# A change to a kernel

A Trainium2 kernel in raw Bass. Each change is traced through the code before it is run; then its result is given, and at the end why.

## The inputs

From the reference program:

~~~python
D_MODEL = 1024
BATCH = 1
SEQ = 256
DEPTH = 2
N_EVEN = (DEPTH + 1) // 2
N_ODD = DEPTH // 2
D_FF = 2816
N_MOD = 9
EPS = 1e-6
ATT_HEADS = 4
ATT_QK_DIM = 64
ATT_V_DIM = 2 * ATT_QK_DIM
QK_COLS = ATT_HEADS * 2 * ATT_QK_DIM
ATT_WIDTH = ATT_HEADS * ATT_V_DIM
Q_BLOCK = 128
POOL_WINDOWS = (2, 4, 8, 16)
POOL_GROUPS = len(POOL_WINDOWS)
POOL_WIDTH = D_MODEL // 2
POOL_GROUP_DIM = POOL_WIDTH // POOL_GROUPS
AB_IN_WIDTH = 2 * QK_COLS + ATT_WIDTH + POOL_WIDTH
MIX_WIDTH = ATT_WIDTH + POOL_WIDTH
CONV_WIDTH = D_MODEL
CONV_K = 3
DN_HEADS = 4
DN_HEAD_DIM = 128
DN_KEY_DIM = DN_HEADS * DN_HEAD_DIM
DN_VAL_DIM = DN_HEADS * DN_HEAD_DIM
DN_CONV = 4
DN_CHUNK = 64
CV_CHANNELS = 512
CV_KERNEL = 31
MLA_HEADS = 4
MLA_Q_LORA = 384
MLA_KV_LORA = 256
MLA_NOPE = 128
MLA_ROPE = 64
MLA_V = 128
ATTN_BLOCK = 128
ROPE_THETA = 10000.0
N_BRANCHES = 3
DEEPNORM_ALPHA = (2 * DEPTH) ** 0.25
DEEPNORM_BETA = (8 * DEPTH) ** -0.25
NORM_EPS = 1e-5
D_IN = sum(IN_SIZES)
def setup_inputs(seed=0):
    out = dict(first_inputs(seed))
    for name, value in second_inputs(seed + 1).items():
        if name != "x":
            out[name + "_2"] = value
    return out
def setup_inputs(seed=0):
    import zlib
    import numpy as np
    out = dict(_drawn_inputs(seed))
    spreads = {}
    factors = {'qk_norm_g': 3.956,
     'lambda_q1': 8.0,
     'lambda_q2': 2.885,
     'subln_g': 2.708,
     'b_gate_2': 8.0,
     'dn_a_log_2': 4.011,
     'dn_dt_bias_2': 3.927,
     'dn_norm_w_2': 8.0,
     'cv_glu_b_2': 8.0,
     'cv_dw_b_2': 8.0,
     'cv_ln_g_2': 8.0,
     'cv_ln_b_2': 8.0,
     'cv_b_pw2_2': 8.0,
     'mla_q_norm_w_2': 8.0,
     'mla_w_uq_2': 2.761,
     'mla_kv_norm_w_2': 8.0}
    for name, (base, spread) in spreads.items():
        noise = np.random.default_rng([zlib.crc32(name.encode()), seed]).standard_normal(out[name].shape)
        drawn = base * np.exp(spread * noise) if base else spread * noise
        out[name] = jnp.asarray(drawn.astype(out[name].dtype))
    for name, factor in factors.items():
        out[name] = (out[name] * factor).astype(out[name].dtype)
    return out
~~~

## The kernel

This version passes the check below. Parts that the changes do not touch are left out, as marked.

~~~python
import math
from contextlib import ExitStack
import concourse.bass as bass
from concourse import mybir
F32 = mybir.dt.float32
F32R = mybir.dt.float32r
BF16 = mybir.dt.bfloat16
I32 = mybir.dt.int32
ALU = mybir.AluOpType
ACT = mybir.ActivationFunctionType
AX = mybir.AxisListType.X
ds = bass.ds
P = 128
T = 256
TT = T // P
D = 1024
KT = D // P
DFF = 2816
PAIRS = DFF // 256
RAW_RING, HI_RING = 5, 4
LEAD = 1
CH = 2048
HEADS = 4
# ... lines 24 to 30 left out
FFN_CH = 2 + 3 * (PAIRS - 1)
# ... lines 32 to 39 left out
EARLY = 4
# ... lines 41 to 45 left out
GATES = 3
MIX_MEM = 12288
def block_kernel(nc, a, out):
    keep = ExitStack()
    with keep:
        def sb(name, shape, dt=F32):
            return keep.enter_context(nc.sbuf_tensor(name, shape, dt))
        def sem(name):
            return keep.enter_context(nc.semaphore(name))
# ... lines 55 to 68 left out
        ident = sb("ident", [P, P])
        ones = sb("ones", [P, P])
# ... lines 71 to 108 left out
        def flat(t):
            names = " ".join(f"d{i}" for i in range(len(t.shape) - 1))
            return t[:].rearrange(f"p {names} -> p ({names})") if len(t.shape) > 2 else t[:]
# ... lines 112 to 120 left out
        ada_acc = carve(6, D)
        gate_row = carve(GATES, D)
        ada_raw = [flat(spare), flat(probs), flat(out_sb)] + [gate_row[:, i, :] for i in range(GATES)]
        inv_count = carve(4, T)
        pool_w = carve(4, P)
        vpad = carve(2, T + 2)
        a_rows = carve(P, parts=85)
        b_rows = carve(2, P, parts=72)
        a_cols = carve(85)
        b_cols = carve(2, 72)
        c_act = carve(KT)
        mod = carve(18, KT)
        norm_col = carve(6, KT)
# ... lines 134 to 157 left out
        xn = shaped(flat(diag), (TT, D))
# ... lines 159 to 195 left out
        par = flat(out_sb)
        rows1, rows2, rows3 = par[0:58, 576:704], par[0:48, 704:832], par[0:124, 832:960]
        kr_ab = weights[0:KR_AB, :]
        raw_d, d_hi, d_lo = flat(work), flat(y_hi), flat(y_lo)
        level_tmp = weights[:, 0:P]
        count_b = weights[:, P:P + 1].bitcast(I32)
        turns = shaped(mix_mem[:, 5 * D:5 * D + 4 * T], (4, T))
        pos_i, angle, turns_f, rope_k = turns[:, 0, :].bitcast(I32), turns[:, 1, :], turns[:, 2, :], turns[:, 3, :].bitcast(I32)
        ps = keep.enter_context(nc.psum_tensor("ps", [P, 8, 512], F32))
        landed = [sem(f"landed{i}") for i in range(RAW_RING)]
        hi_ready = sem("hi_ready")
        lo_ready = sem("lo_ready")
        chunk_used = sem("chunk_used")
# ... lines 209 to 214 stand in the diff
        gate_in = sem("gate_in")
        gate_mm = sem("gate_mm")
        gate_added = sem("gate_added")
# ... lines 218 to 226 left out
        c_ready = sem("c_ready")
# ... lines 228 to 234 left out
        w_ready = sem("w_ready")
        x_hi_ready = sem("x_hi_ready")
        x_lo_ready = sem("x_lo_ready")
# ... lines 238 to 241 left out
        gu_ready = sem("gu_ready")
# ... lines 243 to 247 left out
        lo_half = sem("lo_half")
# ... lines 249 to 332 left out
        A_FFN = (0, FFN_CH + A0_CH, 2 * FFN_CH + A0_CH, 3 * FFN_CH + A0_CH + A1_CH)
# ... lines 334 to 370 left out
        def landing(grp, u):
            if grp == 0:
                return u % ADA_SLOTS, u // ADA_SLOTS + 1
            if grp == 1:
                slot = (0, 1, 2, 6, 7)[u % 5]
                return slot, u // 5 + (4 if slot < 3 else 1)
            n = GROUPS[grp][2] - GROUPS[2][2] + u
            return n % 3, n // 3 + 14
# ... lines 379 to 390 left out
        def gu_bank(i, t):
            return EARLY if (i, t) == (1, 0) else t
# ... lines 393 to 400 left out
            return 7 + 3 * l + j
        def call_n(l, j):
# ... lines 403 to 408 stand in the diff
            return l * 11 + (22 + (0, 4, 7)[j] + 2 * t + b + 1)
        def mod_group(n):
            return (0, 1, 1, 2, 3, 3)[n]
# ... lines 412 to 425 left out
        @block.sync
        def _(sp):
# ... lines 428 to 434 stand in the diff
                n = src.shape[-1]
                dst = raw[s][:, 0:kt * n].rearrange("p (k n) -> p k n", k=kt)
                if kt > 1:
                    sp.dma_start(dst[:, kt // 2:kt, :], src[:, kt // 2:kt, :]).then_inc(landed[s], 16)
                    sp.dma_start(dst[:, 0:kt // 2, :], src[:, 0:kt // 2, :]).then_inc(landed[s], 16)
                else:
                    sp.dma_start(dst[:, :, 0:n // 2], src[:, :, 0:n // 2]).then_inc(landed[s], 16)
                    sp.dma_start(dst[:, :, n // 2:n], src[:, :, n // 2:n]).then_inc(landed[s], 16)
                at.n += 1
            def load_gu(wg, wu, start, half, wait=True):
                s = slot_free(wait)
                dst = raw[s][:].rearrange("p (k n) -> p k n", k=4)
                ks = slice(4 * half, 4 * half + 4)
                sp.dma_start(dst[:, :, 0:256], cols_of(wg, start)[:, ks, :]).then_inc(landed[s], 16)
                sp.dma_start(dst[:, :, 256:512], cols_of(wu, start)[:, ks, :]).then_inc(landed[s], 16)
                at.n += 1
            def cols_of(w, start, n=256):
# ... lines 452 to 470 stand in the diff
                dst = raw_d.rearrange("p (k n) -> p k n", k=2)
                sp.dma_start(dst[:, 0:1, :], src[:, 0:1, :]).then_inc(d_landed, 16)
                sp.dma_start(dst[:, 1:2, :], src[:, 1:2, :]).then_inc(d_landed, 16)
                if gains:
                    ln_gains(*gains)
                pair(PAIRS - 2)
            def ln_gains(l, j):
                for i, part in enumerate("gb"):
                    sp.dma_start(gain_shift[:, i, :], bc(a[f"ln{j + 1}_{part}_2"][l:l + 1, :], (P, D)))\
# ... lines 480 to 501 left out
            def load_kr_ab(w):
                s = slot_free(True)
                dst = raw[s][:, 0:KT * KR_AB].rearrange("p (k n) -> p k n", k=KT)
                sp.dma_start(dst[:, :, 0:64], cols_of(w, C_KR, 64)).then_inc(landed[s], 16)
                sp.dma_start(dst[:, :, 64:KR_AB], cols_of(w, C_AB, 8)).then_inc(landed[s], 16)
# ... lines 507 to 513 left out
                    (53, 77, a["conv_w"].rearrange("o j (t p) -> (o j t) p", p=P))]
            for lo_, hi_, src in rows:
                sp.dma_start(a_rows[lo_:hi_, :], src).then_inc(params_in, 16)
# ... lines 517 to 526 stand in the diff
            mix_a1()
            ffn_a(1, 1, 5)
            assert at.n == A_CHUNKS
            ffn_start(a["ffn1_w_gate_2"][0], a["ffn1_w_up_2"][0])
            for l in range(2):
                ffn_rest(lay("ffn1_w_gate_2", l), lay("ffn1_w_up_2", l), lay("ffn1_w_down_2", l), 3 * l + 6, (l, 0))
                w_in = lay("w_in_2", l)
                for half in range(2):
                    load(cols_of(w_in, C_GATE, 512)[:, 4 * half:4 * half + 4, :], 4)
                for j in range(8):
                    if j == 3:
                        load_kr_ab(w_in)
                    load(cols_of(w_in, 256 * j), KT)
# ... lines 540 to 552 left out
                sp.wait_ge(s_mm, l + 1)
# ... lines 554 to 559 left out
                sp.wait_ge(o_mm, l + 1)
# ... lines 561 to 566 left out
                sp.wait_ge(y_lo_ready, call_y(l, 4))
# ... lines 568 to 577 left out
            for t in range(TT):
                for half in range(2):
                    cols = slice(512 * half, 512 * half + 512)
                    sp.wait_ge(h_ready, at_half(border_b(1, 2), t, half))
                    sp.dma_start(out[0, t * P:(t + 1) * P, cols], xt[:, t, cols]).then_inc(stored, 16)
            sp.wait_ge(stored, 32 * TT)
        @block.gpsimd
        def _(pool):
# ... lines 586 to 592 left out
            def ada_unit(m, k, slot):
                l, m = divmod(m, 9)
                w = a["w_ada"][l].rearrange("(k p) n -> p k n", p=P)
                pool.dma_start(ada_raw[slot].rearrange("p (o n) -> p o n", o=1), w[:, k:k + 1, D * m:D * m + D])\
                    .then_inc(ada_landed[slot], 16)
# ... lines 598 to 606 left out
            g.memset(ident[:], 0.0)
# ... lines 608 to 612 left out
            select(ident[:], ALU.not_equal, 1.0, 0, [[-1, P]], 1)
            select(cmask, ALU.is_ge, NEG, 0, [[-1, P]], 1)
            select(half_sel[:, 0:1], ALU.is_ge, 0.0, QK_DIM - 1, [[0, 1]], -1)
            select(half_sel[:, 1:2], ALU.is_ge, 0.0, -QK_DIM, [[0, 1]], 1)
            pool.drain().then_inc(const_ready, 1)
# ... lines 618 to 624 stand in the diff
                for j in range(2):
                    pool.dma_start(qk_gain[64 * half:64 * half + 64, j:j + 1],
                                   a["qk_norm_g"][0, j, :].rearrange("(p o) -> p o", o=1)).then_inc(params2_in, 16)
# ... lines 628 to 632 left out
            def gate_bias(n, l, m):
                pool.dma_start(gate_row[:, n % GATES, :], bc(a["b_ada"][l:l + 1, D * m:D * m + D], (P, D)))\
                    .then_inc(gate_in, 16)
            def ada_group(grp):
                m0, width, unit0 = GROUPS[grp]
                pool.wait_ge(ada_used, unit0)
# ... lines 639 to 646 left out
                for u in range(KT * width):
                    if grp == 1 and u == 3:
                        pool.wait_ge(xt_done, at_half(0, 1, 1))
                    if u >= LANDINGS[grp]:
                        pool.wait_ge(ada_used, unit0 + u - LANDINGS[grp] + 1)
# ... lines 652 to 720 left out
            for l in range(2):
                pool.wait_ge(h_ready, at_half(3 * l + 6, 1, 1))
# ... lines 723 to 760 left out
        def _(pe):
            at = Place()
            def take(j=0):
                pe.wait_ge(lo_ready, at.n + j + 1)
                return (at.n + j) % HI_RING, (at.n + j) % RAW_RING
            def used(last):
                last.then_inc(chunk_used, 1)
                at.n += 1
            def split_mm(dst, wh, wl, vh, vl, start, stop_):
                pe.matmul(dst, wh, vh, start=start, stop=False, skip_group_check=True)
                pe.matmul(dst, wh, vl, start=False, stop=False, skip_group_check=True)
                return pe.matmul(dst, wl, vh, start=False, stop=stop_, skip_group_check=True)
            def cols_chunk(bank, vh, vl, kt=KT, n=256, waits=None, order=None, first=0, ms=None):
                s = take()
# ... lines 775 to 782 left out
                        last = split_mm(dst, h[:, k, m * P:m * P + P], lw[:, k, m * P:m * P + P],
                                        vh[:, first + k, :], vl[:, first + k, :], i == 0, i == kt - 1)
# ... lines 785 to 791 stand in the diff
                    for i in range(4):
                        k = 4 * half + i
                        last = pe.transpose(ps[:, 4 + 2 * t + half, i * P:i * P + P], src[:, t, k * P:k * P + P], ident[:])
                    last.then_inc(xt_done, 1)
            def gate_up(s, half, t, bank=None, ks=range(4)):
                dst = ps[:, t if bank is None else bank, :]
                h = w_hi[s[0]][:].rearrange("p (k n) -> p k n", k=4)
                lw = w_lo[s[1]][:].rearrange("p (k n) -> p k n", k=4)
                xs = slice(t * P, t * P + P)
                for i in ks:
                    k = 4 * half + i
                    last = split_mm(dst, x_hi[:, k, xs], x_lo[:, k, xs], h[:, i, :], lw[:, i, :],
                                    k == 0, k == KT - 1)
                return last
# ... lines 806 to 825 left out
            def turn_hid(tiles):
                for t in tiles:
                    for k in range(2):
                        at_ = (2 * t + k) * P
                        last = pe.transpose(ps[:, 2, at_:at_ + P], hid[:, at_:at_ + P], ident[:])
                last.then_inc(hid_turned, 1)
            def gate_sum(grp, n):
                j = gate_blocks(grp)[n // 2]
                if n == 0:
                    pe.wait_ge(ada_used, GROUPS[grp][2] + KT * len(gate_blocks(grp)))
                else:
                    pe.wait_ge(gate_added, gates_before(grp) + n)
                pe.matmul(ps[:, 3, :], ones[:], ada_acc[:, j, 512 * (n % 2):512 * (n % 2) + 512], start=True, stop=True)\
                    .then_inc(gate_mm, 1)
            def mod_cols(grp):
                n = 32 * len(col_blocks(grp))
                pe.wait_ge(gate_added, gates_before(grp + 1))
# ... lines 843 to 848 stand in the diff
                def gates(n):
                    if grp is not None and n < 2 * len(gate_blocks(grp)):
                        gate_sum(grp, n)
                def rows(s, half, bank, col):
                    h = w_hi[s[0]][:].rearrange("p (k n) -> p k n", k=4)
                    lw = w_lo[s[1]][:].rearrange("p (k n) -> p k n", k=4)
                    both = ps[:, bank, :].rearrange("p (a n) -> p a n", a=2)
                    for i in range(4):
                        k = 4 * half + i
                        pe.matmul(both, h[:, i, col:col + P], x_both[:, :, k, :], start=(k == 0), stop=False,
                                  skip_group_check=True)
                        last = pe.matmul(ps[:, bank, T:2 * T], lw[:, i, col:col + P], x_hi[:, k, :], start=False,
                                         stop=(k == KT - 1), skip_group_check=True)
                    return last
                def row_pair(i):
# ... lines 864 to 871 left out
                    if turned_before:
                        turn_hid((0, 1))
                        rows(s, 0, g1, P)
                        s2 = take(1)
                        rows(s2, 1, g0, 0)
                        rows(s2, 1, u0, T).then_inc(gu_ready, 1)
# ... lines 878 to 881 left out
                    else:
# ... lines 883 to 887 left out
                        rows(s, 1, u0, T).then_inc(gu_ready, 1)
# ... lines 889 to 894 left out
                def pair(i, with_gates=False):
# ... lines 896 to 902 left out
                    used(gate_up(s, 0, 1))
                    if with_gates:
                        gates(0)
                    if not by_rows(f, i - 1):
                        turn_hid((0, 1))
                    s = take()
                    gate_up(s, 1, 0).then_inc(gu_ready, 1)
                    used(gate_up(s, 1, 1))
                    if with_gates:
                        gates(1)
                    s = take()
                    pe.wait_ge(hid_lo_ready, f * 12 + i)
                    down(*rows_in(s), 0)
# ... lines 916 to 948 stand in the diff
                made(1, 0)
                used(down(*rows_in(s), 0, True))
                alike = PAIRS - 1 if grp is None else PAIRS - 2
                for i in range(2, alike):
                    pair(i)
                if grp is not None:
                    pair(PAIRS - 2, with_gates=True)
                n = PAIRS - 1
                sa = take()
                made(n - 1, 0)
                gate_up(sa, 0, 0)
                made(n - 1, 1)
                turn_hid((0, 1))
                sb_ = take(1)
                gate_up(sb_, 1, 0).then_inc(gu_ready, 1)
# ... lines 964 to 1007 left out
            def attention(item0, heads, score, v_tiles, first=None, fill=None, last_turn=None):
# ... lines 1009 to 1018 left out
                def turn(it):
# ... lines 1020 to 1038 left out
                for it in range(8):
                    if it == 7 and last_turn:
                        last_turn()
                    turn(it)
# ... lines 1043 to 1047 left out
            pe.wait_ge(const_ready, 1)
            pe.wait_ge(const_dve, 1)
            pe.wait_ge(params_in, 6 * 16)
# ... lines 1051 to 1068 stand in the diff
                lw = w_lo[s[1]][:].rearrange("p (k n) -> p k n", k=4)
                xs = slice(t * P, t * P + P)
                for i in parts:
# ... lines 1072 to 1075 left out
            def mix_a0():
                slots = [take()]
                x_ready(1, 0, 0)
                by_tokens(slots[0], 0, 0, 0)
                slots.append(take(1))
                x_ready(1, 0, 1)
# ... lines 1082 to 1086 left out
                pe.wait_ge(mod_ready, mod_group(1) + 1)
                pe.matmul(ps[:, 3, 400:402], ones[0:64, :], lam_prod[:], start=True, stop=True).then_inc(lam_mm, 1)
# ... lines 1089 to 1133 left out
                def pool_sums():
# ... lines 1135 to 1137 left out
                    for i in range(4):
                        dst = ps[:, 4 + i // 2, T * (i % 2):T * (i % 2) + T]
                        pe.matmul(dst, u_tok[:, 0, i * P:i * P + P], band0[:, i, :], start=True, stop=False,
                                  skip_group_check=True)
# ... lines 1142 to 1178 left out
                s1, s2 = out_slots[1], take(1)
# ... lines 1180 to 1182 left out
                s3 = take(2)
                out_rows(s3, (2, 3), 0, final=True).then_inc(acc_ready, 1)
# ... lines 1185 to 1190 left out
            def mix_a1():
                s0 = take()
                x_ready(4, 0, 0)
                by_tokens(s0, 0, 0, 0)
                s1 = take(1)
# ... lines 1196 to 1198 left out
                s2 = take(2)
# ... lines 1200 to 1205 left out
                s3 = take()
                by_tokens(s3, 4, 0, 1)
                used(by_tokens(s3, 4, 1, 3))
                def turn(j):
# ... lines 1210 to 1228 left out
                s0 = take()
# ... lines 1230 to 1249 left out
            def mix_b(l):
# ... lines 1251 to 1263 left out
                s0 = take()
                x_ready(c, 0, 0)
                by_tokens(s0, 0, 0, 3)
                s1 = take(1)
# ... lines 1268 to 1275 left out
                def gates_turned(pair):
                    for m in range(2):
                        for t in range(TT):
                            at_ = (2 * pair + m) * P
# ... lines 1280 to 1354 left out
                def solve_mm(s, bank, i, lhs, rhs, keep_sum):
                    at_ = (i % 4) * P
                    if s == 1:
                        return pe.matmul(ps[:, bank, at_:at_ + P], lhs[:, i, :], rhs[:, i, :], start=not keep_sum, stop=True,
                                         skip_group_check=True)
# ... lines 1360 to 1369 left out
                for h in range(2):
                    pe.matmul(ps[:, 2 + h, :], ident[:], emat[:, 4 * h:4 * h + 4, :], start=True, stop=True,
                              skip_group_check=True)
                pe.wait_ge(tok_done, l + 1)
                for h in range(2):
                    for i, cs in half(h):
                        last = pe.matmul(ps[:, 6 + h, cs], emat[:, i, :], ident[:], start=(i % 4 == 0), stop=True,
                                         skip_group_check=True)
# ... lines 1378 to 1499 left out
                def score(h, j, b, dst):
                    pe.matmul(dst, q_nope[:, h, P * b:P * b + P], k_nope[:, h, 0:P * (b + 1)], start=True, stop=False,
                              skip_group_check=True)
                    pe.matmul(dst, q_rope[:, h // 2, P * b:P * b + P], k_halves[:, h % 2, 0:P * (b + 1)], start=False, stop=False,
                              skip_group_check=True)
# ... lines 1505 to 1544 left out
            for l in range(2):
                def turn_params():
# ... lines 1547 to 1549 left out
                    pe.transpose(ps[:, 3, 128:176], rows2[:], ident[0:48, 0:48]).then_inc(lay_turned, 1)
# ... lines 1551 to 1553 left out
                ffn(l * 2 + 5, border_b(l, 1), xt, xt, last=l == 1)
        @block.scalar
        def _(act):
# ... lines 1557 to 1559 left out
            def convert():
                chunk_here()
                round_of(slice(0, chunk_cols(at.n))).then_inc(hi_ready, 1)
                at.n += 1
# ... lines 1564 to 1570 stand in the diff
                chunk_here()
                round_of(slice(0, chunk_cols(at.n) // 2))
            def second_half():
                n = chunk_cols(at.n)
                round_of(slice(n // 2, n)).then_inc(hi_ready, 1)
                at.n += 1
            def ahead(n):
                while at.n < min(n + lead[0], ALL_CHUNKS):
                    convert()
            def chunk_done(n):
                act.wait_ge(chunk_used, n + 1)
            def squared(c, t):
                dst = flat(spare) if (c, t) == (2, 0) else x_work[:, t, :]
                for half in range(2):
                    if c:
                        act.wait_ge(x_new, at_half(c - 1, t, half))
                    cols = slice(512 * half, 512 * half + 512)
                    f(dst[:, cols], xt[:, t, cols], ACT.Square, scale=1.0 / math.sqrt(D),
                      accum_out=sq_sum[:, t, half:half + 1]).then_inc(squares, 1)
            def normed(c, t):
                act.wait_ge(rstd_ready, 2 * c + t + 1)
                for half in range(2):
                    cols = slice(512 * half, 512 * half + 512)
# ... lines 1594 to 1602 stand in the diff
                        last = f(x_fm[:, t, k, :], turned_x(t, half)[:, i, :], ACT.Identity,
                                 bias=mod[:, 3 * c, k:k + 1], scale=norm_col[:, c, k:k + 1])
                    last.then_inc(w_ready, 1)
            def rounded_x(c, t):
                for half in range(2):
                    act.wait_ge(xt_done, at_half(c, t, half))
                    f(x_hi[:, 4 * half:4 * half + 4, t * P:t * P + P], turned_x(t, half), ACT.Copy).then_inc(x_hi_ready, 1)
            def ffn(f_no, b, back, front=None, back_next=None):
                def row_copies(i, t):
                    ts = slice(t * T, t * T + T)
                    g_bank, u_bank = row_banks(t)
                    if t == 0:
                        act.wait_ge(gu_ready, f_no * PAIRS + (i + 1))
                        act.wait_ge(hid_made, f_no * (2 * PAIRS) + 2 * i)
                        act.wait_ge(hid_lo_ready, f_no * 12 + i)
# ... lines 1618 to 1620 left out
                    f(hid[:, ts], ps[:, u_bank, 0:T], ACT.Copy).then_inc(row_copied, 1)
                def silu(i, t, n):
                    if by_rows(f_no, i):
# ... lines 1624 to 1626 left out
                        act.wait_ge(gate_summed, 2 * row_pairs(f_no, i) + (t + 1))
                        f(silu_g[:, t * T:t * T + T], silu_g[:, t * T:t * T + T], ACT.Silu).then_inc(gate_read, 1)
                        return
                    if t == 0:
                        act.wait_ge(gu_ready, f_no * PAIRS + (i + 1))
# ... lines 1632 to 1634 left out
                def hid_rounded(count, tiles):
                    if by_rows(f_no, count - 1):
                        act.wait_ge(hid_made, f_no * (2 * PAIRS) + 2 * count)
# ... lines 1638 to 1641 left out
                    act.wait_ge(hid_turned, turns(f_no, count))
# ... lines 1643 to 1669 left out
                act.wait_ge(d_landed, f_no * 32 + 32)
# ... lines 1671 to 1691 left out
            f(c_act[:], a_cols[:, 77:85], ACT.Silu).then_inc(c_ready, 1)
# ... lines 1693 to 1718 left out
            def y_round(count0, made, src, pair):
                act.wait_ge(y_made, made)
                f(y_hi[:, 2 * pair:2 * pair + 2, :], src[:, 2 * pair:2 * pair + 2, :], ACT.Copy)\
                    .then_inc(y_hi_ready, 1)
            def mix_a0(b):
# ... lines 1724 to 1729 left out
                for j in range(4):
                    ahead(b + j + 6)
                    chunk_done(b + j + 3)
                    src = ps[:, j % 2, :].rearrange("p (k n) -> p k n", k=2)
                    f(qk[:, 2 * j:2 * j + 2, :], src, ACT.Copy)
                    f(work[:, 2 * j:2 * j + 2, :], src, ACT.Square).then_inc(evac, 1)
# ... lines 1736 to 1740 left out
                def pool_out(i):
                    act.wait_ge(pool_mm, i // 2 + 1)
                    src = pooled_at(i)
                    col = a_cols[:, 49 + i:50 + i]
                    f(work[:, 4 + i, :], src, ACT.Copy, scale=col)
                    return f(y_hi[:, 4 + i, :], src, ACT.Copy, scale=col)
                def heads_out(t):
                    act.wait_ge(at_out, 4 * t + 4)
                    src = ps[:, t, :].rearrange("p (h n) -> p h n", h=HEADS)
                    f(heads_by_half[:, t, :, :], src, ACT.Copy)
                    f(work[:, 0:4, t * P:t * P + P], src, ACT.Square).then_inc(hd_sq, 1)
                def heads_round(t):
                    act.wait_ge(y_made, t + 1)
                    ts = slice(t * P, t * P + P)
                    f(y_hi[:, 0:4, ts], work[:, 0:4, ts], ACT.Copy).then_inc(y_hi_ready, 1)
# ... lines 1756 to 1784 left out
                    ahead(n + 5)
                    y_round(4, 2 + j + 1, work, j)
            def norm_front(c):
# ... lines 1788 to 1794 stand in the diff
                ahead(e + 4)
                squared(c, 0)
                first_half()
                normed(c, 0)
                second_half()
                modulated(c, 0)
# ... lines 1801 to 1804 left out
            for t in range(TT):
                squared(0, t)
# ... lines 1807 to 1814 stand in the diff
            mixer_end(A_MIX[0] + 8, 2)
            a_ffn(1, 2)
            a_ffn(2, 3)
            modulated(4, 1)
# ... lines 1819 to 1822 left out
            def mix_b(l):
# ... lines 1824 to 1837 left out
                def gate_out(g):
# ... lines 1839 to 1845 left out
                    src = ps[:, 3 if g % 2 == 0 else 7, :] if br == 2 else bank(g)
# ... lines 1847 to 1967 left out
                for i in range(2):
                    src = ps[:, i, :].rearrange("p (k n) -> p k n", k=2)
                    f(work[:, 4 + 2 * i:6 + 2 * i, :], src, ACT.Copy)
                    f(y_hi[:, 4 + 2 * i:6 + 2 * i, :], src, ACT.Copy).then_inc(y_hi_ready, 1)
# ... lines 1972 to 1993 left out
        def _(dve):
# ... lines 1995 to 1997 left out
            def convert():
                dve.wait_ge(hi_ready, at.n + 1)
                rest_of(slice(0, chunk_cols(at.n))).then_inc(lo_ready, 1)
# ... lines 2001 to 2005 left out
            def first_half(told=False):
                if at.n < ALL_CHUNKS:
                    dve.wait_ge(hi_ready, at.n + 1)
                    last = rest_of(slice(0, chunk_cols(at.n) // 2))
                    if told:
                        last.then_inc(lo_half, 1)
            def second_half():
# ... lines 2013 to 2015 left out
                rest_of(slice(n // 2, n)).then_inc(lo_ready, 1)
                at.n += 1
            def ahead(n):
                while at.n < min(n + lead[0], ALL_CHUNKS):
                    convert()
            def chunk_done(n):
                dve.wait_ge(chunk_used, n + 1)
# ... lines 2023 to 2032 left out
            def mean_scales():
                v.scalar_tensor_tensor(out=rstd[:, 2:4], in0=small[:, 2:4], scalar=-1.0, in1=rstd[:, 0:2],
# ... lines 2035 to 2041 stand in the diff
                lo_of(x_lo[:, ks, ts], x_fm[:, t, ks, :], x_hi[:, ks, ts]).then_inc(x_lo_ready, 1)
            def x_lo_a(c, t, halves=(0, 1)):
                for half in halves:
                    x_hi_half(c, t, half)
                    dve.drain()
                    x_lo_half(t, half)
            def x_lo_b(c, t):
                ts = slice(t * P, t * P + P)
                for half in range(2):
                    ks = slice(4 * half, 4 * half + 4)
                    dve.wait_ge(x_hi_ready, at_half(c - 6, t, half))
                    lo_of(x_lo[:, ks, ts], ps[:, 4 + 2 * t + half, :].rearrange("p (k n) -> p k n", k=4), x_hi[:, ks, ts])\
                        .then_inc(x_lo_ready, 1)
# ... lines 2055 to 2064 left out
            def square_moment(c, t):
                dve.wait_ge(squares, at_half(c, t, 1))
                v.tensor_scalar(n_moment[:, t:t + 1], sq_sum[:, t, 0:1], sq_sum[:, t, 1:2], A_EPS, ALU.add, ALU.add)\
                    .then_inc(moments, 1)
# ... lines 2069 to 2094 left out
            def ada_unit(grp, u):
                j, k = ordered_blocks(grp)[u // KT], u % KT
                slot, turn = landing(grp, u)
                dve.wait_ge(ada_landed[slot], turn * 16)
                ck = c_act[:, k:k + 1]
                if k == 0:
                    v.tensor_scalar(ada_acc[:, j, :], ada_raw[slot], ck, None, ALU.mult).then_inc(ada_used, 1)
                else:
                    v.scalar_tensor_tensor(out=ada_acc[:, j, :], in0=ada_raw[slot], scalar=ck,
                                           in1=ada_acc[:, j, :], op0=ALU.mult, op1=ALU.add).then_inc(ada_used, 1)
# ... lines 2105 to 2133 left out
            def mod_finish(grp):
# ... lines 2135 to 2149 left out
                dve.drain().then_inc(mod_ready, 1)
            def ffn(f_no, b, back, border, grp=None, params=None):
                def row_sums(i, t):
                    ts = slice(t * T, t * T + T)
                    g_bank, u_bank = row_banks(t)
                    dve.wait_ge(row_copied, 2 * row_pairs(f_no, i) + (t + 1))
                    v.tensor_tensor(silu_g[:, ts], silu_g[:, ts], ps[:, g_bank, T:2 * T], ALU.add).then_inc(gate_summed, 1)
                    v.tensor_tensor(hid[:, ts], hid[:, ts], ps[:, u_bank, T:2 * T], ALU.add)
                def row_made(i, t):
                    ts = slice(t * T, t * T + T)
                    dve.wait_ge(gate_read, f_no * (2 * PAIRS) + (i * 2 + (t + 1)))
# ... lines 2161 to 2163 left out
                def made(i, t):
                    if by_rows(f_no, i):
                        if t == 0:
                            row_sums(i, 0)
                            row_sums(i, 1)
                            row_made(i, 0)
                        else:
                            row_made(i, 1)
                        return
                    if by_rows(f_no, i - 1):
                        dve.drain()
                    dve.wait_ge(gate_read, f_no * (2 * PAIRS) + (i * 2 + (t + 1)))
                    ts = slice(t * T, t * T + T)
                    v.scalar_tensor_tensor(out=hid[:, ts], in0=silu_g[:, ts], scalar=0.5, in1=ps[:, gu_bank(i, t), T:2 * T],
                                           op0=ALU.mult, op1=ALU.mult).then_inc(hid_made, 1)
                def hid_rest(count, tiles):
                    dve.wait_ge(hid_hi_ready, f_no * 12 + count)
# ... lines 2181 to 2228 left out
                else:
# ... lines 2230 to 2232 left out
                    late = 2 if grp == 1 else 0
# ... lines 2234 to 2243 left out
                dve.wait_ge(d_hi_ready, f_no + 1)
# ... lines 2245 to 2307 left out
            v.memset(ones[:], 1.0)
            v.memset(vpad[:], 0.0)
            dve.drain().then_inc(const_dve, 1)
            dve.wait_ge(rows_turned, 1)
            v.tensor_copy(a_cols[:], ps[:, 0, 0:85])
            v.tensor_copy(b_cols[:, 0, :], ps[:, 0, 128:200])
# ... lines 2314 to 2334 stand in the diff
                v.tensor_copy(cmask_b[:], cmask)
                v.tensor_copy(count_f, count_i[:])
# ... lines 2337 to 2345 left out
                v.tensor_scalar(sub_gain[:], a_cols[:, 48:49], 1.0 - LAM_INIT, None, ALU.mult)
# ... lines 2347 to 2375 left out
            def mixer_end(e, c, rows=None, rest=None):
# ... lines 2377 to 2383 left out
                x_lo_a(c, 0, (0,))
                def products(half):
                    if half:
                        x_lo_a(c, 0, (1,))
# ... lines 2388 to 2391 left out
                border_rest(c)
            def a_ffn(f_no, c, grp):
# ... lines 2394 to 2400 stand in the diff
                def root_spread(call):
                    head_scales(call, 4 + call, 16, 1.0 / QK_DIM, A_EPS)
# ... lines 2403 to 2432 left out
                def heads_rest(t):
                    ts = slice(t * P, t * P + P)
                    dve.wait_ge(y_hi_ready, t + 3)
                    lo_of(y_lo[:, 0:4, ts], work[:, 0:4, ts], y_hi[:, 0:4, ts]).then_inc(y_lo_ready, 1)
# ... lines 2437 to 2474 left out
            def mix_a1(b):
                ahead(b + 5)
                for j in range(4):
# ... lines 2478 to 2484 left out
                    for tap in range(3):
                        for i in range(2):
                            t = 2 * j + i
                            col = a_cols[:, 53 + 8 * tap + t:54 + 8 * tap + t]
# ... lines 2489 to 2512 left out
            def mix_b(l):
# ... lines 2514 to 2636 left out
                v.tensor_tensor(emat[:], bmat[:], bc(ident[:].unsqueeze(1), (P, 8, P)), ALU.add).then_inc(e_first, 1)
# ... lines 2638 to 2641 left out
                for c in range(2):
                    col = gl[:, 8, 4:8] if c == 0 else gl[:, 7, 0:4]
# ... lines 2644 to 2752 left out
                for m in range(KT):
                    src = ps[:, (7, 3, 4, 5)[m // 2], T * (m % 2):T * (m % 2) + T]
# ... lines 2755 to 2791 left out
            for l in range(2):
# ... lines 2793 to 2799 left out
                def ln_border(l, j):
                    def border(made, rest, n):
                        ahead(n + 1)
                        centred_x(call_n(l, j), 0, lambda half: dve.wait_ge(acc_ready, acc_count_b(l, j, 0, half)), made)
# ... lines 2804 to 2839 left out
~~~

## The check

Each version is built for the chip and then run in the instruction-level simulator with its race detector on. The run must end, and the outputs must be finite and agree with the reference within bounds. A version can fail by a data race, a semaphore race, a deadlock, NaN or inf, wrong values, a read of memory that it has not written, or a refusal by the build. The simulator fills memory that was never written with NaN and refuses most reads of bytes that still belong to an earlier tile.

## Change 1, to the kernel above

~~~diff
--- before.py
+++ after.py
@@ -209,6 +209,7 @@
         ada_landed = [sem(f"ada_landed{i}") for i in range(ADA_PLACES)]
         ada_used = sem("ada_used")
         cols_summed = sem("cols_summed")
+        first_half_mod = sem("first_half_mod")
         ada_reduced = sem("ada_reduced")
         mod_cols_mm = sem("mod_cols_mm")
         mod_ready = sem("mod_ready")
@@ -403,6 +404,11 @@
             return 6 + 3 * l + j
         def at_half(c, t, half):
             return 4 * c + (2 * t + half + 1)
+        def x_at(c, t, half):
+            return 2 * half + t + 1 if c == 0 else at_half(c, t, half)
+        ADA_BY_DVE = 12
+        def freed(n):
+            return 3 if n == 1 else n + 1
         def acc_count(c, t, b):
             return (0, 0, 4, 7, 11, 15, 18)[c] + (2 * t + b + 1)
         def acc_count_b(l, j, t, b):
@@ -428,7 +434,7 @@
             at = Place()
             def slot_free(wait):
                 if wait and at.n >= RAW_RING:
-                    sp.wait_ge(chunk_used, at.n - RAW_RING + 1)
+                    sp.wait_ge(chunk_used, freed(at.n - RAW_RING))
                 return at.raw_slot()
             def load(src, kt, wait=True):
                 s = slot_free(wait)
@@ -452,19 +458,20 @@
                 return w.rearrange("(k p) n -> p k n", p=P)[:, :, start:start + n]
             def rows_of(w, i):
                 return w.rearrange("(f k p) n -> p f k n", p=P, k=2)[:, i, :, :]
-            def ffn_start(wg, wu, late=False):
-                if late:
-                    sp.wait_ge(ada_used, 10)
+            def ffn_start(wg, wu):
                 load_gu(wg, wu, 0, 0)
-                if late:
-                    sp.wait_ge(ada_used, 16)
                 load_gu(wg, wu, 0, 1)
             def ffn_rest(wg, wu, wd, c, gains=None):
                 def pair(i):
                     load_gu(wg, wu, i * 256 + 256, 0)
                     load_gu(wg, wu, i * 256 + 256, 1)
                     load(rows_of(wd, i), 2)
-                for i in range(PAIRS - 2):
+                if c == 0:
+                    for n, (start, half) in ((3, (0, 0)), (8, (256, 0)), (11, (0, 1)), (12, (256, 1))):
+                        sp.wait_ge(ada_used, n)
+                        load_gu(wg, wu, start, half)
+                    load(rows_of(wd, 0), 2)
+                for i in range(1 if c == 0 else 0, PAIRS - 2):
                     pair(i)
                 sp.wait_ge(x_lo_ready, at_half(c, 1, 1))
                 src = rows_of(wd, PAIRS - 1)
@@ -517,10 +524,11 @@
             sp.dma_start(b_rows[:, :, :], a["b_ada"].rearrange("l (r p) -> r l p", p=P)).then_inc(params_in, 16)
             for t in range(TT):
                 sp.dma_start(xt[:, t, :], a["x"][0, t * P:(t + 1) * P, :]).then_inc(x_in, 16)
-            def ffn_a(l, i, c, late=False):
-                ffn_start(a["ffn_wg"][l, i], a["ffn_wu"][l, i], late)
+            def ffn_a(l, i, c):
+                if c:
+                    ffn_start(a["ffn_wg"][l, i], a["ffn_wu"][l, i])
                 ffn_rest(a["ffn_wg"][l, i], a["ffn_wu"][l, i], a["ffn_wd"][l, i], c)
-            ffn_a(0, 0, 0, True)
+            ffn_a(0, 0, 0)
             mix_a0()
             ffn_a(0, 1, 2)
             ffn_a(1, 0, 3)
@@ -618,7 +626,10 @@
             for u in range(2 * KT):
                 if u >= ADA_SLOTS:
                     pool.wait_ge(ada_used, u - ADA_SLOTS + 1)
-                ada_unit(u // KT, u % KT, landing(0, u)[0])
+                slot, half, k = landing(0, u)[0], u // KT, u % KT
+                both = a["w_ada"][0].rearrange("(k p) n -> p k n", p=P)[:, k, 0:2 * D].rearrange("p (m n) -> p m n", m=2)
+                pool.dma_start(ada_raw[slot].rearrange("p (m n) -> p m n", m=2), both[:, :, 512 * half:512 * half + 512])\
+                    .then_inc(ada_landed[slot], 16)
                 if u == 10:
                     norm_power(0)
             for half in range(2):
@@ -785,7 +796,7 @@
                 if not ms or ms[-1] == n // P - 1:
                     used(last)
             def x_ready(c, t, half):
-                pe.wait_ge(x_lo_ready, at_half(c, t, half))
+                pe.wait_ge(x_lo_ready, x_at(c, t, half))
             def turn_x(c, t, src):
                 for half in range(2):
                     pe.wait_ge(h_ready, at_half(c, t, half))
@@ -843,6 +854,34 @@
                 pe.wait_ge(ada_reduced, grp)
                 pe.matmul(ps[:, 3, 0:n], quads[:], ada_red[:, 0:n // 32, :], start=True, stop=True)\
                     .then_inc(mod_cols_mm, 1)
+            def entry(f, c, src, made):
+                s0 = take()
+                x_ready(c, 0, 0)
+                gate_up(s0, 0, 0)
+                s1 = take(1)
+                x_ready(c, 0, 1)
+                gate_up(s1, 1, 0).then_inc(gu_ready, 1)
+                turn_x(c, 1, src)
+                if f > 4:
+                    s2 = (at.n + 2) % HI_RING, (at.n + 2) % RAW_RING
+                    pe.wait_ge(lo_half, f - 4)
+                    gate_up(s2, 0, 0, EARLY, (0, 1))
+                    pe.wait_ge(lo_ready, at.n + 3)
+                    gate_up(s2, 0, 0, EARLY, (2, 3))
+                else:
+                    s2 = take(2)
+                    gate_up(s2, 0, 0, EARLY)
+                x_ready(c, 1, 0)
+                used(gate_up(s0, 0, 1))
+                x_ready(c, 1, 1)
+                used(gate_up(s1, 1, 1))
+                s3 = take(1)
+                gate_up(s3, 1, 0, EARLY).then_inc(gu_ready, 1)
+                made(0, 0)
+                made(0, 1)
+                turn_hid((0, 1))
+                used(gate_up(s2, 0, 1))
+                used(gate_up(s3, 1, 1))
             def ffn(f, c, src, src_next, grp=None, params=None, last=False):
                 def made(i, t):
                     pe.wait_ge(hid_made, f * (2 * PAIRS) + (i * 2 + (t + 1)))
@@ -916,33 +955,33 @@
                     used(down(*rows_in(s), 1))
                     if with_gates:
                         gates(2)
-                s0 = take()
-                x_ready(c, 0, 0)
-                gate_up(s0, 0, 0)
-                s1 = take(1)
-                x_ready(c, 0, 1)
-                gate_up(s1, 1, 0).then_inc(gu_ready, 1)
-                turn_x(c, 1, src)
-                if f > 4:
-                    s2 = (at.n + 2) % HI_RING, (at.n + 2) % RAW_RING
-                    pe.wait_ge(lo_half, f - 4)
-                    gate_up(s2, 0, 0, EARLY, (0, 1))
-                    pe.wait_ge(lo_ready, at.n + 3)
-                    gate_up(s2, 0, 0, EARLY, (2, 3))
+                if f == 0:
+                    s0 = take()
+                    x_ready(0, 0, 0)
+                    gate_up(s0, 0, 0)
+                    first_unit(13)
+                    x_ready(0, 1, 0)
+                    used(gate_up(s0, 0, 1))
+                    first_unit(14)
+                    first_unit(15)
+                    first_sums(1)
+                    s2 = take()
+                    gate_up(s2, 0, 0, EARLY)
+                    s1 = take(1)
+                    x_ready(0, 0, 1)
+                    gate_up(s1, 1, 0).then_inc(gu_ready, 1)
+                    x_ready(0, 1, 1)
+                    gate_up(s1, 1, 1).then_inc(chunk_used, 1)
+                    s3 = take(2)
+                    gate_up(s3, 1, 0, EARLY).then_inc(gu_ready, 1)
+                    made(0, 0)
+                    made(0, 1)
+                    turn_hid((0, 1))
+                    gate_up(s2, 0, 1).then_inc(chunk_used, 1)
+                    gate_up(s3, 1, 1).then_inc(chunk_used, 1)
+                    at.n += 3
                 else:
-                    s2 = take(2)
-                    gate_up(s2, 0, 0, EARLY)
-                x_ready(c, 1, 0)
-                used(gate_up(s0, 0, 1))
-                x_ready(c, 1, 1)
-                used(gate_up(s1, 1, 1))
-                s3 = take(1)
-                gate_up(s3, 1, 0, EARLY).then_inc(gu_ready, 1)
-                made(0, 0)
-                made(0, 1)
-                turn_hid((0, 1))
-                used(gate_up(s2, 0, 1))
-                used(gate_up(s3, 1, 1))
+                    entry(f, c, src, made)
                 s = take()
                 pe.wait_ge(hid_lo_ready, f * 12 + 1)
                 down(*rows_in(s), 1, True)
@@ -1051,18 +1090,33 @@
             pe.transpose(ps[:, 0, 0:85], a_rows[:], ident[0:85, 0:85])
             pe.transpose(ps[:, 0, 128:200], b_rows[:, 0, :], ident[0:72, 0:72])
             pe.transpose(ps[:, 0, 256:328], b_rows[:, 1, :], ident[0:72, 0:72]).then_inc(rows_turned, 1)
-            def first_sums(m):
-                pe.wait_ge(ada_used, KT * m + KT)
-                for t in range(KT):
-                    last = pe.matmul(ps[:, 2, KT * m + t:KT * m + t + 1], ada_acc[:, m, t * P:t * P + P], ones[:, 0:1],
-                                     start=(m == 0 and t == 0), stop=True, skip_group_check=True)
+            def first_sums(half):
+                pe.wait_ge(ada_used, KT if half == 0 else ADA_BY_DVE)
+                for m in range(2):
+                    for t in range(4):
+                        col = KT * m + 4 * half + t
+                        at_ = 512 * m + t * P
+                        last = pe.matmul(ps[:, 2 + half, col:col + 1], ada_acc[:, half, at_:at_ + P], ones[:, 0:1],
+                                         start=(half == 0 and m == 0 and t == 0), stop=True, skip_group_check=True)
                 last.then_inc(cols_summed, 1)
+            def first_unit(u):
+                slot, turn = landing(0, u)
+                k = u % KT
+                pe.wait_ge(ada_landed[slot], turn * 16)
+                for m in range(2):
+                    for t in range(4):
+                        col = KT * m + 4 + t
+                        at_ = 512 * m + t * P
+                        last = pe.matmul(ps[:, 3, col:col + 1], ada_raw[slot][:, at_:at_ + P], c_act[:, k:k + 1],
+                                         start=(u == ADA_BY_DVE and m == 0 and t == 0), stop=False, skip_group_check=True)
+                if u == 15:
+                    pe.wait_ge(ada_used, ADA_BY_DVE)
+                    last.then_inc(ada_used, 16 - ADA_BY_DVE)
+            pe.wait_ge(c_ready, 1)
             first_sums(0)
             turn_x(0, 0, xn)
-            pe.wait_ge(ada_used, KT + 4)
-            for _ in range(6):
-                pe.matmul(ps[:, 3, :], ident[:], flat(vpad)[:, 0:512], start=True, stop=True)
-            first_sums(1)
+            turn_x(0, 1, xn)
+            first_unit(12)
             ffn(0, 0, xn, xn, 1)
             def by_tokens(s, first_k, t, bank, parts=range(4)):
                 h = w_hi[s[0]][:].rearrange("p (k n) -> p k n", k=4)
@@ -1564,7 +1618,7 @@
             def chunk_here():
                 act.wait_ge(landed[at.raw_slot()], 32 * (at.n // RAW_RING + 1))
                 if at.n >= HI_RING:
-                    act.wait_ge(chunk_used, at.n - HI_RING + 1)
+                    act.wait_ge(chunk_used, freed(at.n - HI_RING))
             def round_of(cols):
                 return f(w_hi[at.hi_slot()][:, cols], raw[at.raw_slot()][:, cols], ACT.Copy)
             def first_half():
@@ -1594,9 +1648,12 @@
                     f(xn[:, t, cols], xt[:, t, cols], ACT.Copy, scale=n_rstd[:, t:t + 1]).then_inc(h_ready, 1)
             def turned_x(t, half):
                 return ps[:, 4 + 2 * t + half, :].rearrange("p (k n) -> p k n", k=4)
-            def modulated(c, t):
-                act.wait_ge(mod_ready, mod_group(c) + 1)
-                for half in range(2):
+            def modulated(c, t, halves=(0, 1)):
+                if halves == (0,):
+                    act.wait_ge(first_half_mod, 1)
+                else:
+                    act.wait_ge(mod_ready, mod_group(c) + 1)
+                for half in halves:
                     act.wait_ge(xt_done, at_half(c, t, half))
                     for i in range(4):
                         k = 4 * half + i
@@ -1788,7 +1845,8 @@
                 return lambda t: squared(c, t), lambda t: normed(c, t)
             def a_ffn(f_no, c):
                 if c < 5:
-                    ffn(f_no, A_FFN[f_no], lambda: modulated(c, 1), norm_front(c + 1), lambda: modulated(c + 1, 0))
+                    ffn(f_no, A_FFN[f_no], (lambda: modulated(c, 1)) if c else (lambda: None), norm_front(c + 1),
+                        lambda: modulated(c + 1, 0))
                 else:
                     ffn(f_no, A_FFN[f_no], lambda: modulated(c, 1), None, lambda: rounded_x(c + 1, 0))
             def mixer_end(e, c):
@@ -1807,8 +1865,12 @@
             normed(0, 0)
             normed(0, 1)
             ahead(1)
-            modulated(0, 0)
+            modulated(0, 0, (0,))
+            modulated(0, 1, (0,))
             ahead(2)
+            modulated(0, 0, (1,))
+            ahead(3)
+            modulated(0, 1, (1,))
             a_ffn(0, 0)
             modulated(1, 1)
             mix_a0(A_MIX[0])
@@ -2035,7 +2097,7 @@
                                        op0=ALU.mult, op1=ALU.mult).then_inc(hd_scale, 1)
             def x_hi_half(c, t, half):
                 ks, ts = slice(4 * half, 4 * half + 4), slice(t * P, t * P + P)
-                dve.wait_ge(w_ready, at_half(c, t, half))
+                dve.wait_ge(w_ready, x_at(c, t, half))
                 v.tensor_copy(x_hi[:, ks, ts], x_fm[:, t, ks, :])
             def x_lo_half(t, half):
                 ks, ts = slice(4 * half, 4 * half + 4), slice(t * P, t * P + P)
@@ -2314,21 +2376,33 @@
             v.tensor_copy(b_cols[:, 1, :], ps[:, 0, 256:328])
             dve.drain().then_inc(cols_ready, 1)
             dve.wait_ge(c_ready, 1)
-            for u in range(2 * KT):
-                ada_unit(0, u)
+            def first_steps(units):
+                for u in units:
+                    ada_unit(0, u)
+                    dve.drain()
+                    if u in (3, 4):
+                        square_moment(0, u - 3)
+            def first_cols(half):
+                ts = slice(4 * half, 4 * half + 4)
+                dve.wait_ge(cols_summed, half + 1)
+                v.tensor_tensor(mod[:, 0:2, ts], ps[:, 2 + half, 0:2 * KT].rearrange("p (m t) -> p m t", m=2)[:, :, ts],
+                                b_cols[:, 0, 0:2 * KT].rearrange("p (m t) -> p m t", m=2)[:, :, ts], ALU.add)
                 dve.drain()
-                if u in (3, 4):
-                    square_moment(0, u - 3)
-            dve.wait_ge(cols_summed, 2)
-            v.tensor_tensor(mod[:, 0:2, :].rearrange("p m t -> p (m t)"), ps[:, 2, 0:2 * KT], b_cols[:, 0, 0:2 * KT],
-                            ALU.add)
-            dve.drain()
-            v.scalar_tensor_tensor(out=norm_col[:, 0, :], in0=mod[:, 1, :], scalar=1.0, in1=a_cols[:, 0:8],
-                                   op0=ALU.add, op1=ALU.mult)
-            dve.drain().then_inc(mod_ready, 1)
+                v.scalar_tensor_tensor(out=norm_col[:, 0, ts], in0=mod[:, 1, ts], scalar=1.0, in1=a_cols[:, ts],
+                                       op0=ALU.add, op1=ALU.mult)
+                dve.drain().then_inc(mod_ready if half else first_half_mod, 1)
+            first_steps(range(KT))
             ahead(1)
-            x_lo_a(0, 0)
+            first_cols(0)
+            first_steps((8, 9))
+            x_lo_a(0, 0, (0,))
+            x_lo_a(0, 1, (0,))
+            first_steps((10, 11))
             ahead(2)
+            first_cols(1)
+            ahead(3)
+            x_lo_a(0, 0, (1,))
+            x_lo_a(0, 1, (1,))
             def tables():
                 v.tensor_reduce(quads[:, 0:32], ident[:].rearrange("p (c n) -> p n c", n=32), AX, ALU.add)
                 v.tensor_copy(ident_b[:], ident[:])
@@ -2394,7 +2468,8 @@
                 def back():
                     if f_no == 0:
                         tables()
-                    x_lo_a(c, 1)
+                    else:
+                        x_lo_a(c, 1)
                 ffn(f_no, A_FFN[f_no], back, border_a(c + 1, f_no) if c < 5 else border_6, grp)
             a_ffn(0, 0, 1)
             def mix_a0(b):
~~~

### Trace

1. Hunks in order.
- New semaphore `first_half_mod`; helpers `x_at`, `ADA_BY_DVE = 12`, `freed`.
- `slot_free` waits on `chunk_used` for `freed(...)`.
- SP loads the first four FFN chunks in a new order, behind `ada_used` 3, 8, 11, 12; `ffn_a` skips `ffn_start` for c = 0.
- Pool loads each of 16 units as a k row of two 512-column halves into `ada_raw[slot]`, raising `ada_landed`.
- PE `x_ready` uses `x_at`; the old opening moves into `entry`; f == 0 gets its own opening (banks 0 to 4).
- PE `first_sums` goes by halves (banks 2 and 3); `first_unit` multiplies units 12 to 15 straight from `ada_raw` into bank 3 and adds 4 to `ada_used`.
- ACT `chunk_here` uses `freed`; `modulated` takes halves; startup is reordered.
- DVE takes units 0 to 11, with `first_cols` and `x_lo_a` by halves; `back` skips `x_lo_a` for f_no 0.

2. Chunk order. SP now loads chunk 0 = (0, half 0), 1 = (256, half 0), 2 = (0, half 1), 3 = (256, half 1), 4 = down 0. PE takes s0 at n = 0 and `used` makes n = 1. Then s2 = `take()` is chunk 1, s1 = `take(1)` is chunk 2, s3 = `take(2)` is chunk 3, and `at.n += 3` gives 4. The weights match the calls.

3. Chunk release. `chunk_used` becomes 1 after chunk 0, 2 after chunk 2, 3 after chunk 1, 4 after chunk 3. `freed(0)` = 1, `freed(1)` = 3, `freed(2)` = 3, `freed(3)` = 4. Chunk 1 finishes at count 3, so its slot is not reused early. That holds.

4. x halves. DVE produces (t0,h0), (t1,h0), (t0,h1), (t1,h1), so `x_lo_ready` runs 1, 2, 3, 4; `x_at(0,t,half) = 2*half + t + 1` gives exactly 1, 2, 3, 4. ACT raises `w_ready` in the same order. The last count is 4 = `at_half(0,1,1)`, so SP's later wait is unchanged.

5. Values in bank 3. `first_unit(12)` starts with `start=True` at its first matmul only; the other seven columns find clear bits and overwrite. Units 13 to 15 accumulate, and `first_sums(1)` adds with `start=False` to the same columns `KT*m + 4 + t`. The Trainium skill's PSUM page states this rule: without the first flag a matmul adds where the bit is set and overwrites where it is clear. Bank 2 works likewise for half 0. The arithmetic is right if `ada_acc[:, 1]` is complete when read.

6. Bank 4 early. `gate_up(s2, 0, 0, EARLY)` overwrites the turned x of (t0,h0). ACT read it in `modulated(0, 0, (0,))`, and `x_ready(0,0,0)` comes after DVE consumed that output. Closed. Bank 0 held the parameter transposes; DVE read them before its units, hence before `x_lo_ready` 1. Closed.

7. Deadlock. Chunk 2 needs `ada_used` 11 and chunk 3 needs 12. DVE's units 10 and 11 follow the first two `x_lo_a` halves, which need ACT's two `modulated(..., (0,))` calls, issued before `ahead(2)` and `ahead(3)`. Even with one extra chunk of lead, `ahead(1)` needs only chunk 1, at `ada_used` 8, reached before DVE's `ahead(1)`. No cycle appears in the printed order.

8. `ada_used` now has two incrementing engines. DVE adds one per unit, 0 to 11. PE adds 4:
`if u == 15: pe.wait_ge(ada_used, ADA_BY_DVE)` followed by `last.then_inc(ada_used, 16 - ADA_BY_DVE)`.
Question: does the wait hold back the increment? `last` is the eighth matmul of unit 15, already issued by the loop above. The wait is a later instruction on the PE stream, and `then_inc` attaches to the earlier matmul. The PSUM page of the Trainium skill says an engine-attached update fires on that instruction's completion. So the 4 is added when the matmul completes. The wait does not gate it.

9. Can other edges order DVE's units 10 and 11 before that matmul? Slots: group 1 takes up slots 0, 1, 2 at turn 4, which fits 16 units over six slots (three turns each); unit 15 is slot 3, turn 3. Its DMA waits for `ada_used >= 15 - 6 + 1 = 10`, meaning units 0 to 9. PE before unit 15 waits on `const_ready`, `const_dve`, `params_in`, `ada_used` 8, `h_ready` 1 to 4, `lo_ready` 1, `x_lo_ready` 1 and 2, `c_ready`, and the landings of 12, 13, 14 (counts 7, 8, 9). `x_lo_ready` 2 comes from `x_lo_a(0, 1, (0,))`, which DVE issues before `first_steps((10, 11))`. Nothing orders units 10 and 11 before PE's increment.

10. Values by hand. After unit 9 the count is 10. If unit 15's matmul finishes then, the count is 14. SP's waits for 11 and 12 pass by the PE increment instead of DVE's. The PE wait for 12, and the same wait inside `first_sums(1)`, pass too, though `ada_acc[:, 1]` lacks units 10 and 11. In the other order the count goes 11, 12, 16. The waits at 11 and 12 can therefore be met by different increments.

11. Consequence. On the early schedule `first_sums(1)` reads `ada_acc[:, 1]` while DVE still writes it, a data race following from the semaphore one. On a slow PE schedule (twelve 512-column matmuls precede units 14 and 15) DVE may finish first and the values come out right, yet the increments stay unordered for the detector.

12. Slot reuse. Group 1's `pool.wait_ge(ada_used, 16)` needs all 12 DVE increments and the 4, so the PE-read slots are released properly. Closed by the total.

13. Forecast. Layout, chunk order, x counts, PSUM bits and slot release all check out. The fault left is the unguarded +4 on `ada_used`: the waits for 11 and 12 can be met by either engine's increment on every build, while wrong values need an early PE. A semaphore race is expected first.

Verdict before the run: it fails with a semaphore race (chance of passing: 14 in 100).

### Result

The version failed with a semaphore race.

~~~text
SemaphoreRace: PE (I-2100) increments semaphore 116:ada_used from 12 to 16 and is not ordered after SP (I-72)'s wait for it >= 11, which can be met by DVE (I-18849) (incremented it to 11) and also by this update: on hardware the wait may pass after either.
~~~

## Trying a fix

Steps 8 to 10 found this: PE's update of `ada_used` from 12 to 16 is unordered against SP's wait for 11, which DVE met here. PE must wait for `ADA_BY_DVE` before unit 15's matmuls; its other waits already precede what they guard.

~~~diff
--- before.py
+++ after.py
@@ -1103,4 +1103,6 @@
                 slot, turn = landing(0, u)
                 k = u % KT
+                if u == 15:
+                    pe.wait_ge(ada_used, ADA_BY_DVE)
                 pe.wait_ge(ada_landed[slot], turn * 16)
                 for m in range(2):
@@ -1111,5 +1113,4 @@
                                          start=(u == ADA_BY_DVE and m == 0 and t == 0), stop=False, skip_group_check=True)
                 if u == 15:
-                    pe.wait_ge(ada_used, ADA_BY_DVE)
                     last.then_inc(ada_used, 16 - ADA_BY_DVE)
             pe.wait_ge(c_ready, 1)
~~~

The +4 now follows all twelve DVE increments, which include those that SP's waits for 11 and 12 count, so neither can be met early. The total stays 16. The new wait cannot close a cycle: units 10 and 11 need chunk 0 and the turned first halves, which PE issued earlier. What remains is a second fault in left-out lines that the race hid, such as a count tied to the old order. Chance of passing: 77 in 100.

The patched version passed the check.

The run confirms that moving the wait ahead of unit 15's matmuls cures the fault in the simulator; the patched version was not run on a chip. The total of 16 and SP's four `ada_used` waits stay. Given up: none of unit 15's eight matmuls may now run before DVE finishes unit 11. The try's "must" is stricter than needed: a wait placed just before the eighth matmul, which carries the update, would order the update as well. In the forecast, "which PE issued earlier" holds for the turned halves; SP loads chunk 0.

## Why change 1 failed

An increment that a wait for at least a count did not count is safe when it is ordered after that wait, or after the increments that the wait counted. It races when it is ordered after neither and the wait can also be met by it in place of one that the wait counted. SP's waits and PE's update needed only the second order: DVE raises the count in its own order, so a PE update held until 12 follows everything that SP's waits for 11 and 12 count. In the failing version the hold was written after the matmul that carries the update, so it held back only what came later.

The kernel before the change also waited on `ada_used` from SP, for 10 and 16, but there, in the printed lines, DVE alone incremented it.

On a chip, SP's wait appears only to pace loads, so the reported pair is likely harmless there. The same early increment could let `first_sums(1)` read an unfinished `ada_acc` (not run).

The trace in hindsight. The outcome was reached by the right cause. Steps 8 to 10 decided it, and step 13's "The fault left is the unguarded +4" is borne out: the patched version passes with only unit 15's matmuls, and with them that increment, held back. The early reading of step 11 was likely not met in the reported run, where the count had reached 12 before PE's update. Step 11's "twelve" is low: two `gate_up` calls on chunk 0 put 24 512-column matmuls before units 14 and 15, 12 of them after the wait for `x_lo_ready` 2. Step 9's "three turns each" is false for six slots: 16 units give slots 0 to 3 three turns and slots 4 and 5 two, which leaves unit 15 at slot 3, turn 3. The pass agrees with the checks of steps 2 to 7 in the simulator. Step 9's six slots and step 12's 16 rest in part on left-out lines.

To carry over. When a second engine starts to increment a counting semaphore, check for each wait that does not count the new update that the update is ordered after that wait itself or after the increments that the wait counts. Check too that a wait meant to hold back an increment precedes the instruction that carries it.
